# A change to a kernel

A Trainium2 kernel in raw Bass. Each change is traced through the code before it is run; then its result is given, and at the end why.

## The inputs

From the reference program:

~~~python
D_MODEL = 2048
BATCH = 1
SEQ = 256
DEPTH = 2
CTX_LEN = 256
GRID_W = 64
EPS = 1e-6
POOL_WINDOWS = (2, 4, 8, 16)
POOL_W = D_MODEL // 2
POOL_GROUP = POOL_W // len(POOL_WINDOWS)
CONV_W = D_MODEL // 2
CONV_K = 3
EVEN_IN = 2 * POOL_W + 4 * CONV_W
HG_DK = 128
HG_HEADS = D_MODEL // HG_DK
HG_DV = D_MODEL // HG_HEADS
HG_K = HG_HEADS * HG_DK
HG_V = HG_HEADS * HG_DV
ODD_IN = 3 * HG_K + 2 * HG_V
CHUNK = 64
N_EVEN = (DEPTH + 1) // 2
N_ODD = DEPTH // 2
ROPE_THETA = 10000.0
ROPE_DIM = 64
Q_BLOCK = 128
NORM_EPS = 1e-6
NEG_INF = -1e30
DA_HEADS = 4
DA_QK_DIM = 64
DA_V_DIM = 128
DA_WIDTH = DA_HEADS * DA_V_DIM
DA_SUBLN_EPS = 1e-5
SW_HEADS = 16
SW_KV_HEADS = 2
SW_HEAD_DIM = 64
SW_WINDOW = 128
SW_WIDTH = SW_HEADS * SW_HEAD_DIM
SW_KV_WIDTH = SW_KV_HEADS * SW_HEAD_DIM
MLA_HEADS = 4
MLA_NOPE_DIM = 128
MLA_ROPE_DIM = 64
MLA_V_DIM = 128
MLA_Q_RANK = 512
MLA_KV_RANK = 512
MLA_WIDTH = MLA_HEADS * MLA_V_DIM
D_MIX = DA_WIDTH + SW_WIDTH + MLA_WIDTH
D_IN = 5952
def setup_inputs(seed=0):
    out = dict(first_inputs(seed))
    for name, value in second_inputs(seed + 1).items():
        if name != "x":
            out[name + "_2"] = value
    return out
def setup_inputs(seed=0):
    import zlib
    import numpy as np
    out = dict(_drawn_inputs(seed))
    spreads = {}
    factors = {'ev_conv_b': 8.0,
     'diff_subln_w_2': 10.553,
     'sink_logits_2': 27.149,
     'mla_q_norm_w_2': 8.0,
     'mla_kv_norm_w_2': 7.73}
    for name, (base, spread) in spreads.items():
        noise = np.random.default_rng([zlib.crc32(name.encode()), seed]).standard_normal(out[name].shape)
        drawn = base * np.exp(spread * noise) if base else spread * noise
        out[name] = __import__('jax').numpy.asarray(drawn.astype(out[name].dtype))
    for name, factor in factors.items():
        out[name] = (out[name] * factor).astype(out[name].dtype)
    return out
~~~

## The kernel

This version passes the check below. Parts that the changes do not touch are left out, as marked.

~~~python
import concourse.bass as bass
from concourse import mybir
from contextlib import ExitStack, contextmanager
import math
import numpy as np
F32 = mybir.dt.float32
F32R = mybir.dt.float32r
I32 = mybir.dt.int32
ACT = mybir.ActivationFunctionType
ALU = mybir.AluOpType
AX = mybir.AxisListType
P = 128
# ... lines 13 to 34 left out
OUT_ORDER = [x for m in range(16) for x in ["w"] + ["a"] * OUT_ADA.get(m, 0)]
# ... lines 36 to 118 left out
        self.start, self.cut, self.raw, self.spl, self.arrived = start, cut, raw, spl, arrived
# ... lines 120 to 126 left out
        n, cut, raw = RAW, RAW, [0] * RAW
# ... lines 128 to 162 left out
HYB_LOADS = [{"kvr": 4, "uq_nope": 4, "uq_rope": 4, "ukv_k": 4, "ukv_v": 4}.get(BLOCKS[b][0], 1) for b in BLOCK_OF] + [1] * 16
# ... lines 164 to 174 left out
USE45 = [x for i in sorted(AFTER) for x in AFTER[i] if x.split()[0] in ("norm", "score", "weigh")]
USE67 = [x for i in sorted(AFTER) for x in AFTER[i] if x.split()[0] in ("turn", "flip")]
TURNS = [x.split()[1] for i in sorted(AFTER) for x in AFTER[i] if x.startswith("turn")]
# ... lines 178 to 183 left out
def first_block_and_hybrid(nc, a):
    ctx = ExitStack()
    with ctx:
# ... lines 187 to 471 left out
        def _(act):
# ... lines 473 to 609 left out
            for m in range(2, 16):
                hi(out0(m))
                for r in spreads.get(m, ()):
# ... lines 613 to 638 left out
                                               scale=modA[:, 2 * i + k, v:v + 1], bias=adaT[:, 48 + 2 * i + k, v:v + 1])
                ins.then_inc(s_ph, 1)
                act.wait_ge(s_ph, KT + n + 1)
                nc.scalar.activation(hTh[:, 2 * i:2 * i + 2, v * SEQ:(v + 1) * SEQ], unit_rows(n), ACT.Copy).then_inc(s_phi, 1)
            def save(X, base):
                act.wait_ge(s_xa, base + 4)
                for t in range(2):
                    act.dma_start(x_save[t * P:(t + 1) * P, :], X[:, t, :]).then_inc(s_save, 16)
            def save_tile(t, X):
                act.wait_ge(s_xa, 2 * t + 2)
                if t:
                    act.wait_ge(s_save, 16)
                act.dma_start(x_save[t * P:(t + 1) * P, :], X[:, t, :]).then_inc(s_save, 16)
            root_table()
            act.wait_ge(s_pm, 1)
            act.wait_ge(s_tile, 1)
            last_square(0, 4, SQ0)
            act.wait_ge(s_qP, 6)
            for u in (2, 3):
                load_x(u, x_of, XB0)
            x_square(0)
            for u in (4, 5):
                load_x(u, x_of, XB0)
            save_tile(0, X4)
            act.wait_ge(s_tile, 2)
            last_square(1, 4, SQ0)
            x_square(1)
            for u in (6, 7):
                load_x(u, x_of, XB0)
            save_tile(1, X4)
            act.wait_ge(s_tile, 3)
            last_square(2, 4, SQ0)
            hi(st.chunk("hg", 0, 0), 10 * P)
            act.wait_ge(s_l1m, 1)
            unit(0)
            x_square(2)
            act.wait_ge(s_used, out0(15).piece(1))
            last_square(3, 4, SQ0)
            unit(1)
            hi(st.chunk("hg", 0, 1), 10 * P)
            unit(2)
            x_square(3)
            unit(3)
            unit(4)
            hi(st.chunk("hg", 0, 2), 10 * P)
            for n in (5, 6, 7):
                unit(n)
            for c in range(3, 8):
                hi(st.chunk("hg", 0, c), 10 * P)
                if c < 7:
                    unit(2 * c + 2)
                    unit(2 * c + 3)
            def head(h, split, comp=True, fin=True):
                split(0)
                if comp:
                    act.wait_ge(s_used, st.chunk("hg", h, 0).piece(1) - 2)
                    act.wait_ge(s_kdr, h * 2)
                    for d in range(2):
                        nc.scalar.activation(Z[:, d, :], ps[:, d, :], ACT.Exp, scale=-1.0).then_inc(s_hev, 1)
                    nc.scalar.activation(IT, ps[:, 2, :], ACT.Copy).then_inc(s_hev, 1)
                    nc.scalar.activation(Q, ps[:, 3, 0:SEQ], ACT.Copy)
                    act.wait_ge(s_sgr, h)
                    nc.scalar.activation(SG, ps[:, 3, SEQ:TOK], ACT.Copy)
                    nc.scalar.activation(GH, ps[:, 3, SEQ:TOK], ACT.Exp, scale=-1.0).then_inc(s_hev, 1)
                split(1)
                def log_forget(d):
                    act.wait_ge(s_f, h * 2 - 1 + d)
                    nc.scalar.activation(R[:, d, :], R[:, d, :], ACT.Ln).then_inc(s_ln, 1)
                def decays(d):
                    act.wait_ge(s_b, h * 2 - 1 + d)
                    last = B[:, d, :].rearrange("p (n c) -> p n c", c=CHUNK)[:, :, CHUNK - 1] if d == 0 else \
                        B[:, d, :].rearrange("p (n c) -> p n c", c=CHUNK)[:, :, 0]
                    nc.scalar.activation(R[:, d, :], R[:, d, :], ACT.Exp)
                    nc.scalar.activation(QD[:, d, :], B[:, d, 0:SEQ], ACT.Exp)
                    nc.scalar.activation(KI[:, d, :], B[:, d, 0:SEQ], ACT.Exp, scale=-1.0)
                    nc.scalar.activation(DEC[:, d, :], last, ACT.Exp).then_inc(s_ex, 1)
                if fin:
                    square_head(h - 1)
                if comp:
                    act.wait_ge(s_vT, h)
# ... lines 719 to 733 stand in the diff
            def square_head(h):
                act.wait_ge(s_o, h)
                nc.scalar.activation(OS, pO, ACT.Square).then_inc(s_osq, 1)
            def head_rms(h):
                act.wait_ge(s_sq, h)
                step(nc.scalar.activation(RH, pQ, ACT.Ln, scale=1.0 / P, bias=eps)).done()
                nc.scalar.activation(RH, RH, ACT.Exp, scale=-0.5).then_inc(s_rso, 1)
            def head_chunks(h):
                return lambda c: hi(st.chunk("hg", h, c), 10 * P)
            act.wait_ge(s_l1, 1)
            act.dma_start(posi, a["positions_2"][0].rearrange("(t p) -> t p", t=2)).then_inc(s_pos, 16)
            for q in range(4):
                spread(8 + q, q, 0, GB1)
            act.wait_ge(s_ang, 1)
            nc.scalar.activation(csn, csn, ACT.Sin).then_inc(s_sin, 1)
            act.wait_ge(s_save, 32)
            act.wait_ge(s_plo, 2 * KT)
            head(1, head_chunks(1), fin=False)
            with act.Fori(2, HEADS) as h, step.loop(h, 2, HEADS - 2, 1):
                head(h, head_chunks(h))
# ... lines 754 to 760 stand in the diff
            square_head(HEADS)
            head_rms(HEADS)
            x_rows = lambda t: x_save[t * P:(t + 1) * P, :]
            act.wait_ge(s_y1, HEADS + 1)
            high_y(KT - 1, Y1[:, KT - 1, :], SEQ)
            for u in range(2):
                load_x(u, x_rows, XB1)
            for m in range(7, 16):
                hi(st.chunk("out1", m // 8, m % 8))
                if m == 11:
                    act.wait_ge(s_yl, 2 * KT)
                    for u in range(2, 4):
                        load_x(u, x_rows, XB1)
                if m in (8, 9):
                    act.wait_ge(s_used, st.chunk("out1", 0, m - 2).piece(1))
                    y_squares(2, 2 * (m - 8), m - 8, SQ1)
                if m == 13:
                    act.wait_ge(s_used, st.chunk("out1", 1, 3).piece(1))
                    y_squares(2, 0, 2, SQ1)
            def enter(L, last, SQ):
                def high(i):
                    t, j = ENTER[i]
                    act.wait_ge(s_pt, 2 * KT + L * 8 + 4 * t + j + 1)
                    for k in range(4 * j, 4 * j + 4):
                        g = PCOL["pre_norm_w_2"] + L * KT + k
                        ins = nc.scalar.activation(hTh[:, k, t * P:(t + 1) * P], x_turned(t, j)[:, k % 4, :], ACT.Copy, scale=prm[:, g:g + 1])
                    ins.then_inc(s_phi, 1)
                def x_square(t):
                    step(nc.scalar.activation(JX, XN[:, t, :], ACT.Square, accum_out=part[:, 8 + t:9 + t])).done()
                    return nc.scalar.activation(rsh[:, t:t + 1], part[:, 8 + t:9 + t], ACT.Sqrt, scale=1.0 / D, bias=eps)
                root_table()
                act.wait_ge(s_pm, L + 2)
                act.wait_ge(s_tile, L + 4)
                last_square(0, 2, SQ)
                hyb_split(L, 0)
                high(0)
                hyb_split(L, 1, (0,))
                high(1)
                act.wait_ge(s_used, last.piece(1))
                last_square(1, 2, SQ)
                hyb_split(L, 1, (1,))
                save(XN, L * 4 + 8)
                for i in range(2, 8):
                    high(i)
                hyb_split(L, 2)
                x_square(0)
                hyb_split(L, 3)
                x_square(1).then_inc(s_sqp, 1)
            def hyb_split(L, i, halves=(0, 1)):
                width = {"kvr": 4 * 320, "uq_rope": 4 * 256}.get(BLOCKS[BLOCK_OF[i]][0], 4 * BLK) if i < NPROJ else 4 * BLK
                hi(st.chunk("hyb", L, i), width, halves)
            def hyb_layer(L):
                count = lambda total, n: L * total + n
                banks = lambda b: ps[:, 2 * (b % 2):2 * (b % 2) + 2, :]
                enter(L, st.chunk("hyb", 0, NPROJ + 15) if L else st.chunk("out1", 1, 7), SQN if L else SQ1)
                for i, n in enumerate(("q1", "k1", "q2", "k2")):
                    act.dma_start(LQ[:, i, :], a[f"diff_lambda_{n}_2"][bass.ds(L, 1), :].rearrange("o n -> (o n)").partition_broadcast(P)).then_inc(s_lp, 16)
                act.dma_start(SUB, a["diff_subln_w_2"][bass.ds(L, 1), :].rearrange("o n -> (o n)").partition_broadcast(P)).then_inc(s_lp, 16)
                act.dma_start(SNK, a["sink_logits_2"][bass.ds(L, 1), :].rearrange("o n -> (o n)").partition_broadcast(P)).then_inc(s_lp, 16)
                act.wait_ge(s_save, L * 32 + 64)
                def read67(x):
                    return count(len(USE67), USE67.index(x) + 1)
                def done(i):
                    b = BLOCK_OF[i]
                    act.wait_ge(s_used, st.chunk("hyb", L, i).piece(1))
                    return b, BLOCKS[b][0]
                def move(name, i):
                    b, _ = done(i)
                    if name in ("cq", "ckv"):
                        v = ("cq", "ckv").index(name)
                        dst = (SR, VC)[v]
                        act.wait_ge(s_rsh, L + 1)
                        for t in range(2):
                            step(nc.scalar.activation(dst[:, t, :], banks(b)[:, t, :], ACT.Square, scale=rsh[:, t:t + 1], accum_out=qss[:, 2 * v + t:2 * v + t + 1])).done()
                        nc.scalar.activation(dst, banks(b), ACT.Copy).then_inc(s_bm[b % 2], 1)
                        step(nc.scalar.activation(qrs[:, 2 * v:2 * v + 2], qss[:, 2 * v:2 * v + 2], ACT.Ln, scale=1.0 / 512, bias=eps)).done()
                        nc.scalar.activation(qrs[:, 2 * v:2 * v + 2], qrs[:, 2 * v:2 * v + 2], ACT.Exp, scale=-0.5).then_inc(s_qs, 1)
                    elif name in ("uq_nope", "ukv_k"):
                        dst = QN if name == "uq_nope" else KN
                        nc.scalar.activation(dst.rearrange("p (a b) c -> p a b c", a=2), banks(b).rearrange("p a (b c) -> p a b c", b=2),
# ... lines 841 to 896 left out
                def after(i):
                    for what in AFTER.get(i - 1, []):
                        n = int(what.split()[1]) if what.startswith("weigh") else 0
                        if n < NPAIR - 1:
                            weigh(n)
                    for what in AFTER.get(i, []):
                        verb, arg = what.split()
# ... lines 904 to 944 left out
        def _(pe):
# ... lines 946 to 1116 left out
            for n in range(4):
# ... lines 1118 to 1124 left out
                out_block([out0(4 * n + c) for c in range(2 if n == 3 else 4)], 4, 4 * (n % 2),
                          (lambda k: pe.wait_ge(s_yl, k + 1)) if n == 0 else None, {0: spread_gates, 1: second_sum}.get(n))
# ... lines 1127 to 1245 left out
            def head(h, chunk, comp=True, fin=True):
                for c in range(8):
# ... lines 1248 to 1250 left out
                    if comp and c == 0:
# ... lines 1252 to 1254 left out
                    if comp and c == 3:
                        k_turn(h, 0)
                    if comp and c == 4:
                        state_scores(h, 0)
                    if comp and c == 5:
                        k_turn(h, 1)
                    if comp and c == 7:
# ... lines 1262 to 1355 left out
            def hyb_layer(L):
# ... lines 1357 to 1483 left out
                for i in range(4, 2 * NPROJ):
                    project(i // 2, i % 2)
                    for what in AFTER.get(i, []):
                        verb, arg = what.split()
# ... lines 1488 to 1523 left out
        def _(dve):
# ... lines 1525 to 1823 left out
            for m in range(2, 16):
# ... lines 1825 to 1827 left out
                for r in diags.get(m, ()):
# ... lines 1829 to 1837 left out
                for i in range(OUT_ADA.get(m, 0)):
# ... lines 1839 to 1888 left out
            dve.sem_inc(s_sc, 2)
            nc.vector.memset(SC, 0.0).then_inc(s_l1, 1)
            dve.wait_ge(s_l1, 1)
            dve.wait_ge(s_qT, 6)
            gate_scale(1)
            for r in range(8, 12):
                gate_diag(r)
            dve.wait_ge(s_pos, 16)
            nc.vector.tensor_copy(posr, posi).then_inc(s_posf, 1)
            dve.wait_ge(s_posT, 1)
            step(nc.vector.tensor_copy(posf, ps[:, 5, 0:2])).done()
            for t in range(2):
                step(nc.vector.tensor_scalar(ang[:, 32 * t:32 * t + 32], C("invf"), posf[:, t:t + 1], None, ALU.mult))
            step.done()
            step(nc.vector.tensor_scalar(turns_, ang, 1.0 / TWO_PI, ROUND, ALU.mult, ALU.add)).done()
            step(nc.vector.tensor_scalar(turns_, turns_, -ROUND, None, ALU.add)).done()
            for piece in (PI_HI, PI_MID, PI_LO):
                step(nc.vector.scalar_tensor_tensor(out=ang, in0=turns_, scalar=-piece, in1=ang, op0=ALU.mult, op1=ALU.add)).done()
            step(nc.vector.tensor_scalar(ang, ang, 3.1415925, -3.1415925, ALU.min, ALU.max)).done()
            step(nc.vector.scalar_tensor_tensor(out=turns_, in0=ang, scalar=-1.0, in1=ang, op0=ALU.mult, op1=ALU.max)).done()
            nc.vector.tensor_scalar(csn[:, 0:64], turns_, -1.0, 1.5707963267948966, ALU.mult, ALU.add).then_inc(s_ang, 1)
            dve.wait_ge(s_sin, 1)
            dve.wait_ge(s_save, 32)
            chunked = lambda x: x.rearrange("p (n c) -> p n c", c=CHUNK)
            def head(h, split, comp=True, fin=True):
                def bound(x, d):
                    return x[:, bass.ds(h + (d * KT - 1), 1)]
                def gates(d, between):
                    dve.wait_ge(s_hev, h * 4 - 3 + d)
                    step(nc.vector.tensor_scalar(R[:, d, :], Z[:, d, :], 1e30, 1.0, ALU.min, ALU.add)).done()
                    step(nc.vector.tensor_scalar(Z[:, d, :], Z[:, d, :], 1e30, bound(oml, d), ALU.min, ALU.mult))
                    step(nc.vector.reciprocal(R[:, d, :], R[:, d, :])).done()
                    between()
                    step(nc.vector.tensor_tensor(Z[:, d, :], Z[:, d, :], R[:, d, :], ALU.mult)).done()
                    nc.vector.tensor_scalar(R[:, d, :], R[:, d, :], bound(oml, d), bound(lb, d), ALU.mult, ALU.add).then_inc(s_f, 1)
                def decay_sums(d):
                    dve.wait_ge(s_ln, h * 2 - 1 + d)
                    o, i = (B[:, 0, :], R[:, 0, :]) if d == 0 else (B[:, 1, ::-1], R[:, 1, ::-1])
                    step(nc.vector.tensor_tensor_scan(o, C("reset"), i, 0.0, ALU.mult, ALU.add)).done()
                    edge = CHUNK - 1 if d == 0 else 0
                    nc.vector.tensor_tensor(chunked(R[:, d, :]), chunked(B[:, d, :])[:, :, edge:edge + 1].broadcast_to([P, NCH, CHUNK]),
                                            chunked(B[:, d, :]), ALU.subtract).then_inc(s_b, 1)
                def keys(d):
                    dve.wait_ge(s_ex, h * 2 - 1 + d)
                    nc.vector.tensor_tensor(R[:, d, :], R[:, d, :], Z[:, d, :], ALU.mult)
                    nc.vector.tensor_tensor(QD[:, d, :], QD[:, d, :], Q, ALU.mult)
                    nc.vector.tensor_tensor(KI[:, d, :], KI[:, d, :], Z[:, d, 0:SEQ], ALU.mult).then_inc(s_kdr, 1)
                def k_move(d):
                    dve.wait_ge(s_kT, h * 2 - 1 + d)
                    nc.vector.tensor_copy(KD, pT.rearrange("p (a b) -> p a b", a=4)).then_inc(s_kd, 1)
                def states(h, d):
                    dve.wait_ge(s_ds, h * 2 - 1 + d)
                    at = lambda n: ps[:, 5 + n % 2, (n // 2) * P:(n // 2 + 1) * P]
                    step(nc.vector.tensor_copy(SX[:, 0, :], at(ORDER[d][0]))).done()
                    src = SX[:, 0, :]
                    for j in range(1, 7):
                        n = ORDER[d][j]
                        if j == 6:
                            dve.wait_ge(s_scp, h * 2 - 1 + d)
                        dst = SX[:, j % 2, :] if j < 3 else ST[:, d, ORDER[d][j + 1] * P:(ORDER[d][j + 1] + 1) * P]
                        ins = nc.vector.scalar_tensor_tensor(out=dst, in0=src, scalar=DEC[:, d, n:n + 1], in1=at(n),
                                                             op0=ALU.mult, op1=ALU.add)
                        if j < 6:
                            step(ins).done()
                        src = dst
                    ins.then_inc(s_st, 1)
                    nc.vector.copy_predicated(SC[:, d, :].rearrange("p (a b) -> p a b", a=2),
                                              C(("mask_f", "mask_b")[d]).bitcast(I32).unsqueeze(1).broadcast_to([P, 2, P]),
                                              pT[:, 0:SEQ].rearrange("p (a b) -> p a b", a=2)).then_inc(s_sc, 1)
                def head_out(h):
                    dve.wait_ge(s_rso, h)
                    y = Y1[:, bass.ds(h - 1, 1), :].rearrange("p a b -> p (a b)")
                    step(nc.vector.tensor_tensor(OS, pO, RH, ALU.mult)).done()
                    nc.vector.tensor_tensor(y, OS, y, ALU.mult).then_inc(s_y1, 1)
                split(0)
                if fin:
                    states(h - 1, 1)
                if not comp:
                    head_out(h - 1)
                    return
# ... lines 1969 to 1980 stand in the diff
                dve.wait_ge(s_hev, h * 4)
                step(nc.vector.tensor_scalar(GH, GH, 1.0, None, ALU.add)).done()
                step(nc.vector.reciprocal(GH, GH)).done()
                nc.vector.scalar_tensor_tensor(out=Y1[:, bass.ds(h - 1, 1), :].rearrange("p a b -> p (a b)"), in0=SG,
                                               scalar=prm[:, bass.ds(h + (PCOL["od_onorm_g"] - 1), 1)], in1=GH,
                                               op0=ALU.mult, op1=ALU.mult).then_inc(s_sgr, 1)
                states(h, 0)
                split(6)
                k_move(1)
                split(7)
            def head_chunks(h):
                return lambda c: lo(st.chunk("hg", h, c), 10 * P)
            head(1, head_chunks(1), fin=False)
            with dve.Fori(2, HEADS) as h, step.loop(h, 2, HEADS - 2, 25):
                head(h, head_chunks(h))
# ... lines 1996 to 2002 stand in the diff
            low_y(KT - 1, Y1[:, KT - 1, :], SEQ, KT)
            for m in range(7, 16):
                lo(st.chunk("out1", m // 8, m % 8))
                if m in (8, 9):
                    dve.wait_ge(s_used, st.chunk("out1", 0, m - 2).piece(1))
                    scale_y(2, 2 * (m - 8), m - 8, X1, GB1, 16)
                if m == 13:
                    dve.wait_ge(s_used, st.chunk("out1", 1, 3).piece(1))
                    scale_y(2, 0, 2, X1, GB1, 16)
                    part_mean(2)
            def enter(L, last, G, need, arrived, buffers):
                def split(i, halves=(0, 1)):
                    lo(st.chunk("hyb", L, i), 4 * BLK, halves)
                def low(i):
                    t, j = ENTER[i]
                    dve.wait_ge(s_phi, 2 * KT + L * 8 + i + 1)
                    for k in range(4 * j, 4 * j + 4):
                        g = PCOL["pre_norm_w_2"] + L * KT + k
                        tok = slice(t * P, (t + 1) * P)
                        ins = nc.vector.scalar_tensor_tensor(out=hTl[:, k, tok], in0=x_turned(t, j)[:, k % 4, :], scalar=prm[:, g:g + 1],
                                                             in1=hTh[:, k, tok].bitcast(F32), op0=ALU.mult, op1=ALU.subtract)
                        if k % 2:
                            ins.then_inc(s_plo, 1)
                dve.wait_ge(s_tile, L + 4)
                finish_tile(0, 2, XN, G, need, arrived, buffers)
                split(0, (0,))
                low(0)
                split(0, (1,))
                split(1, (0,))
                low(1)
                split(1, (1,))
                dve.wait_ge(s_used, last.piece(1))
                finish_tile(1, 2, XN, G, need, arrived, buffers)
                for i in range(2, 6):
                    low(i)
                split(2)
                for i in range(6, 8):
                    low(i)
                dve.wait_ge(s_sqp, L * 9 + 25)
                step(nc.vector.reciprocal(rsh, rsh)).done()
                for t in range(2):
                    step(nc.vector.tensor_scalar(cosr[:, t, :], cosv[:, t, :], rsh[:, t:t + 1], None, ALU.mult))
                    ins = nc.vector.tensor_scalar(sinr[:, t, :], sinv[:, t, :], rsh[:, t:t + 1], None, ALU.mult)
                ins.then_inc(s_rsh, 1)
                dve.wait_ge(s_rsh, L + 1)
                split(3)
            def hyb_layer(L):
                count = lambda total, n: L * total + n
                banks = lambda b: ps[:, 2 * (b % 2):2 * (b % 2) + 2, :]
                def split(i, halves=(0, 1)):
                    lo(st.chunk("hyb", L, i), {"kvr": 4 * 320, "uq_rope": 4 * 256}.get(BLOCKS[BLOCK_OF[i]][0], 4 * BLK), halves)
                enter(L, st.chunk("hyb", 0, NPROJ + 15) if L else st.chunk("out1", 1, 7), GBN if L else GB1,
                      32 if L else 23, lambda u: L * 16 + (48 if u < 2 else 32), XBN if L else XB1)
                dve.wait_ge(s_plo, L * KT + 3 * KT)
                def lambdas():
                    dve.wait_ge(s_lp, L * 96 + 96)
                    lq = LQ.rearrange("p (i j) d -> p i j d", j=2)
                    step(nc.vector.tensor_tensor(lq[:, :, 0, :], lq[:, :, 0, :], lq[:, :, 1, :], ALU.mult)).done()
                    nc.vector.tensor_reduce(lamt[:, 0:2], lq[:, :, 0, :], AX.X, ALU.add).then_inc(s_lam, 1)
                    step(nc.vector.tensor_scalar(SUB, SUB, C("eps")[:, bass.ds(L + 4, 1)], None, ALU.mult))
                    step(nc.vector.tensor_scalar(NSK, SNK, -1.0, None, ALU.mult))
                    dve.wait_ge(s_lamx, count(1, 1))
                    step(nc.vector.tensor_tensor(lamt[:, 2:3], lamt[:, 0:1], lamt[:, 1:2], ALU.subtract)).done()
                    step(nc.vector.tensor_scalar(lamt[:, 3:4], lamt[:, 2:3], C("eps")[:, bass.ds(L + 2, 1)], None, ALU.add)).done()
                    step(nc.vector.tensor_scalar(NL, lamt[:, 3:4], -1.0, None, ALU.mult)).done()
                def rope(src, dst, heads, normed=False):
                    tables = (cosv, sinv) if normed else (cosr, sinr)
                    c, s = (x.unsqueeze(2).broadcast_to([P, 2, heads, 32]) for x in tables)
                    tm = TM[:, :, 0:32 * heads].rearrange("p t (h d) -> p t h d", d=32)
                    x1, x2, o1, o2 = src[:, :, :, 0:32], src[:, :, :, 32:64], dst[:, :, :, 0:32], dst[:, :, :, 32:64]
                    step(nc.vector.tensor_tensor(o1, x1, c, ALU.mult))
                    step(nc.vector.tensor_tensor(tm, x2, s, ALU.mult)).done()
                    step(nc.vector.tensor_tensor(o1, o1, tm, ALU.subtract)).done()
                    step(nc.vector.tensor_tensor(o2, x2, c, ALU.mult))
                    step(nc.vector.tensor_tensor(tm, x1, s, ALU.mult)).done()
                    return nc.vector.tensor_tensor(o2, o2, tm, ALU.add)
                def move(name, i):
                    b = BNUM[name]
                    dve.wait_ge(s_used, st.chunk("hyb", L, i).piece(1))
                    if name in ("cq", "ckv"):
# ... lines 2083 to 2219 left out
                def after(i):
                    for what in AFTER.get(i - 2, []):
                        n = int(what.split()[1]) if what.startswith("weigh") else 0
                        if PAIRS[n][0] == "a" and n < NPAIR - 1:
                            weigh(n)
                    for what in AFTER.get(i, []):
                        verb, arg = what.split()
# ... lines 2227 to 2234 left out
                def flips(i):
                    for what in AFTER.get(i + 1, []):
                        if what.startswith("flip"):
                            flip(int(what.split()[1]))
                split(4, (0,))
                for i in range(6, 2 * NPROJ - 1):
                    flips(i)
                    if i + 3 < 2 * NPROJ:
                        split((i + 3) // 2, ((i + 3) % 2,))
# ... lines 2244 to 2298 left out
~~~

## The check

Each version is built for the chip and then run in the instruction-level simulator with its race detector on. The run must end, and the outputs must be finite and agree with the reference within bounds. A version can fail by a data race, a semaphore race, a deadlock, NaN or inf, wrong values, a read of memory that it has not written, or a refusal by the build. The simulator fills memory that was never written with NaN and refuses most reads of bytes that still belong to an earlier tile.

## Change 1, to the kernel above

~~~diff
--- before.py
+++ after.py
@@ -719,15 +719,14 @@
                     nc.scalar.activation(V1, pT.rearrange("p (a b) -> p a b", a=4), ACT.Copy).then_inc(s_v, 1)
                     log_forget(0)
                 split(2)
+                split(3)
                 if fin:
                     head_rms(h - 1)
                 if comp:
                     decays(0)
-                split(3)
+                split(4)
                 if comp:
                     log_forget(1)
-                split(4)
-                if comp:
                     decays(1)
                 for c in range(5, 8):
                     split(c)
@@ -754,7 +753,7 @@
             def out_chunks(c):
                 if c < 7:
                     hi(st.chunk("out1", 0, c))
-                for k in {0: range(4), 1: range(4, 8), 2: range(8, 12), 4: range(12, 15)}.get(c, ()):
+                for k in {0: range(4), 1: range(4, 8), 2: range(8, 12), 4: range(12, 14), 5: (14,)}.get(c, ()):
                     act.wait_ge(s_y1, k + 2)
                     high_y(k, Y1[:, k, :], SEQ)
             head(HEADS, out_chunks)
@@ -1969,12 +1968,13 @@
                 gates(0, lambda: split(1))
                 split(2)
                 decay_sums(0)
-                gates(1, lambda: split(3))
+                split(3)
+                gates(1, lambda: None)
                 keys(0)
+                split(4)
                 if fin:
                     head_out(h - 1)
                 decay_sums(1)
-                split(4)
                 keys(1)
                 k_move(0)
                 split(5)
@@ -1996,7 +1996,7 @@
             def out_chunks(c):
                 if c < 7:
                     lo(st.chunk("out1", 0, c))
-                for k in {0: range(4), 1: range(4, 8), 2: range(8, 12), 4: range(12, 15)}.get(c, ()):
+                for k in {0: range(4), 1: range(4, 8), 2: range(8, 12), 4: range(12, 14), 5: (14,)}.get(c, ()):
                     low_y(k, Y1[:, k, :], SEQ, KT)
             head(HEADS, out_chunks)
             head(HEADS + 1, lambda c: None, comp=False)
~~~

### Trace

1. The hunks in order.
 - ACT `head`: `split(3)` moves ahead of `head_rms(h-1)` and `decays(0)`. `split(4)` moves ahead of `log_forget(1)`. Buffers RH, R, QD, KI, DEC, the split weight ring; semaphores s_sq, s_rso, s_b, s_ex, s_f, s_ln.
 - ACT `out_chunks`: k=14 goes from c=4 to c=5 (Y1[:,14], hTh, s_y1).
 - DVE `head`: `split(3)` leaves the inside of `gates(1)` and precedes it. `split(4)` moves ahead of `head_out(h-1)` and `decay_sums(1)`.
 - DVE `out_chunks`: the same k=14 move for `low_y`.

2. ACT order for h is now: split 0, Z/IT/Q/SG/GH, split 1, square_head(h-1), V1, log_forget(0), split 2, split 3, head_rms(h-1), decays(0), split 4, log_forget(1), decays(1), splits 5 to 7. DVE order: split 0, states(h-1,1), gates(0) with split 1, split 2, decay_sums(0), split 3, gates(1), keys(0), split 4, head_out(h-1), decay_sums(1), keys(1), k_move(0), split 5. Both still issue splits 0 to 7 in ascending order, so ring counts keep their order.

3. Can ACT `split(3)` before `decays(0)` close a cycle? PE has `if comp and c == 3: k_turn(h, 0)`, which needs keys(0), hence s_ex from decays(0). ACT split 3 needs arrived weights and a free slot, meaning an earlier chunk (at most 2) consumed. Chunks 0 to 2 precede c == 3 on PE. In the old DVE order split 3 stood inside gates(1), also ahead of keys(0), and a low split needs the high part, so keys(0) already depended on ACT split 3. No new edge arises there.

4. Can `split(4)` before `log_forget(1)` do so? ACT split 4 needs at most chunk 3 consumed. The PE action at c == 3 needs keys(0): ACT has issued decays(0), and DVE keys(0) waits only for that. `gates(1)` waits `s_hev` for h*4-2, posted near the top of ACT head. Then DVE split 4 needs ACT split 4, and both lie after keys(0). `k_turn(h, 1)` at c == 5 needs keys(1), after split 4 on both engines; chunk 4 can run meanwhile. No cycle among the printed waits.

5. Does head_rms/head_out stall? square_head(h-1) comes before split 2 and posts s_osq; PE sums squares and posts s_sq. Lines 1248 to 1250 and 1252 to 1254 are left out, so the exact c is unseen, but high splits 2 and 3 now come before ACT's wait in `head_rms(h-1)`, and split 3 itself waits for arrived weights and a free slot, as in step 3. DVE head_out waits `s_rso` for h-1, posted before decays(0), which keys(0) has already awaited. It cannot block.

6. Data between DVE and ACT on R[:,1]: gates(1) ends with s_f = 2h; log_forget(1) waits `h * 2 - 1 + d` = 2h, posts s_ln 2h; decay_sums(1) waits 2h, posts s_b 2h; decays(1) waits 2h; keys(1) waits s_ex 2h. For h=2 all are 4, for h=9 they are 18, for h=16 they are 32. Inside gates(1) the empty `between()` follows `step(...reciprocal...).done()`, which completes the earlier R write before the Z multiply.

7. Does the late head_out expose OS, RH, pO or pQ? ACT rewrites OS only after `wait_ge(s_o, h)`. PE's output for h needs states(h,1), issued by DVE in the following head, after head_out(h-1). RH is rewritten after s_sq for h, later still. Chunk 4 formerly implied head_out; now it does not. The c == 4 work is state_scores, whose results DVE reads at `ps[:, 5 + n % 2, ...]` and `pT`, while head_out reads pO. The declaration of those views is left out; the printed uses give no overlap.

8. QD, KI and DEC for d=1: decays(1) stays after square_head's s_o wait, so PE has finished head h-1, and DVE's DEC read in states(h-1,1) precedes decay_sums(1), whose s_b gates the write.

9. The tail. In head(16), head_out(15) writes Y1[:,14]. ACT k=14 waits s_y1 >= 16; k=13 waits 15, met by the previous head. With DVE split 4 now ahead of head_out(15), k=14 at c=4 would have made DVE wait on its own later work; at c=5, head_out(15) is already issued, so high_y(14) gets its 16. The order 12, 13, 14, 15 is unchanged on both engines.

10. Is y 14 then late for PE? The waits for finished outputs name out1 chunk (0,6), then (0,7), (1,3), (1,7): this fits block 0 as four chunks of four K tiles each, so k 12 to 15 first matter at chunk 6. Split 5 comes before it. Y 15 arrives even later and is accommodated. PE's exact wait is left out.

11. `step.loop(..., 25)` and `(..., 1)`: the same step calls remain in each body, only reordered, so 25 and 1 hold, as does the later `L*9+25` on s_sqp.

12. No fault emerges. The riskiest access is low_y(14) on Y1[:,14]; it is closed by `act.wait_ge(s_y1, k + 2)` and by k=14 moving behind head_out. Remaining doubt rests on the unseen PE lines. A pass is forecast.

Verdict before the run: it passes the check (chance of passing: 87 in 100).

### Result

The version passed the check. It also gave the right result on a Trainium2 chip.

## Why change 1 passed

A near version deadlocked:

~~~text
DeadlockException: Deadlock detected!
simulate(): machine quiescent with 25 timeline(s) still parked — deadlock:
  core 0 I-16489: parked on SemWait { wait: SyncWait { sync_type: semaphore, id: 146, ant_name: Some("y_high"), wait_mode: sem_ge_imm, wait_value: Some(31), wait_reg: None }, receive_overhead_ns: 7 }
  core 0 I-18347: parked on SemWait { wait: SyncWait { sync_type: semaphore, id: 96, ant_name: Some("barrier_Pool_Activation_PE_DVE_SP_gather"), wait_mode: sem_ge_imm, wait_value: Some(4), wait_reg: None }, receive_overhead_ns: 8 }
[cut]
~~~

From that version to this one:

~~~diff
--- before.py
+++ after.py
@@ -754,5 +754,5 @@
                 if c < 7:
                     hi(st.chunk("out1", 0, c))
-                for k in {0: range(4), 1: range(4, 8), 2: range(8, 12), 4: range(12, 15)}.get(c, ()):
+                for k in {0: range(4), 1: range(4, 8), 2: range(8, 12), 4: range(12, 14), 5: (14,)}.get(c, ()):
                     act.wait_ge(s_y1, k + 2)
                     high_y(k, Y1[:, k, :], SEQ)
@@ -1997,5 +1997,5 @@
                 if c < 7:
                     lo(st.chunk("out1", 0, c))
-                for k in {0: range(4), 1: range(4, 8), 2: range(8, 12), 4: range(12, 15)}.get(c, ()):
+                for k in {0: range(4), 1: range(4, 8), 2: range(8, 12), 4: range(12, 14), 5: (14,)}.get(c, ()):
                     low_y(k, Y1[:, k, :], SEQ, KT)
             head(HEADS, out_chunks)
~~~

The most fragile place is tile 14 in `head(HEADS, out_chunks)`. Change 1 puts DVE `split(4)` before `head_out(h - 1)`. At h = 16, `head_out(15)` writes Y1[:,14] and gives the `s_y1` increment that ACT awaits as `act.wait_ge(s_y1, k + 2)`, 16 for k = 14.

The near version kept `4: range(12, 15)`. ACT `high_y(14)` then waited for `head_out(15)`, while DVE sat in `low_y(14)` inside `split(4)`, ahead of that same `head_out(15)`. The message shows a wait on "y_high" for 31. It does not name the engine or k. Sixteen tiles of the first output projection plus 15 make 31, so this is likely `low_y(14)`; its wait line is left out.

The passing version has `4: range(12, 14), 5: (14,)` on both engines, and DVE calls `split(5)` after `head_out(h - 1)`. Tile 13 may stay at c = 4, because its producer `head_out(14)` ran in the previous head. In the kernel before the change, `split(4)` stood after `head_out(h - 1)`, which protected tile 14 there.

The deciding rule comes from the code, and the message supports it: one engine's in-order program may not wait for work that depends on its own later instruction.

The trace in hindsight. The forecast was right. Step 9 decided it: it recounts correctly (k = 14 needs `s_y1` 16, k = 13 needs 15) and describes the near version's cycle. Step 4 contains one false phrase, "both lie after keys(0)": only DVE `split(4)` follows `keys(0)`, while ACT `split(4)` follows `decays(0)`. Its conclusion does not depend on this. Step 3's "at most 2" bounds the chunk; the slot depth itself is left out. Steps 5, 7 and 10 rest partly on left-out PE lines or view declarations. The pass settles, for the simulator, the doubt in step 10 about whether tile 14 at chunk 5 reaches PE in time, and the overlap doubt in step 7. The chip run gave the right result too.

To carry over. When a callback that consumes a produced tile is moved ahead of its producer on the same engine, recompute at the last loop trip which tile index each callback needs, and check that its producer is issued earlier on that engine.
